# A change to a kernel

A Trainium2 kernel in raw Bass. Each change is traced through the code before it is run; then its result is given, and at the end why.

## The inputs

From the reference program:

~~~python
D_MODEL = 1024
BATCH = 1
SEQ = 256
DEPTH = 2
N_META = 16
BLK = 128
PAD = BLK - N_META
ROPE_THETA = 10000.0
EPS = 1e-6
NEG = -1e30
FOX_HEADS = 8
FOX_DH = 64
MLA_HEADS = 8
MLA_NOPE = 64
MLA_ROPE = 32
MLA_V = 64
MLA_QLORA = 384
MLA_KVLORA = 256
SWA_HEADS = 8
SWA_KV_HEADS = 2
SWA_DH = 64
WINDOW = 128
BRANCH_W = 512
N_BRANCH = 3
SPLIT_SIZES = (
    FOX_HEADS * FOX_DH, FOX_HEADS * FOX_DH, FOX_HEADS * FOX_DH, FOX_HEADS, BRANCH_W,
    MLA_QLORA, MLA_KVLORA, MLA_ROPE, BRANCH_W,
    SWA_HEADS * SWA_DH, SWA_KV_HEADS * SWA_DH, SWA_KV_HEADS * SWA_DH, BRANCH_W,
    N_BRANCH * D_MODEL,
)
N_IN = sum(SPLIT_SIZES)
MIX_W = D_MODEL // 4
N_BRANCH_2 = 4
CHUNK = 64
ROPE_BASE = 10000.0
CONV_K = 4
RET_HEADS = 4
RET_DK = MIX_W // RET_HEADS
RET_DV = MIX_W // RET_HEADS
SSD_HEADS = 4
SSD_P = MIX_W // SSD_HEADS
SSD_N = 128
SSD_GROUPS = 2
SSD_CONV_CH = MIX_W + 2 * SSD_GROUPS * SSD_N
GLA_HEADS = 4
GLA_DK = MIX_W // (2 * GLA_HEADS)
GLA_DV = MIX_W // GLA_HEADS
def setup_inputs(seed=0):
    out = dict(first_inputs(seed))
    for name, value in second_inputs(seed + 1).items():
        if name != "x":
            out[name + "_2"] = value
    return out
def setup_inputs(seed=0):
    import zlib
    import numpy as np
    out = dict(_drawn_inputs(seed))
    spreads = {}
    factors = {'norm_g': 3.106,
     'g_cq': 8.0,
     'g_ckv': 6.299,
     'sinks': 5.607,
     'ret_norm_g_2': 20.437,
     'ssd_conv_b_2': 3.099,
     'ssd_norm_g_2': 11.948,
     'gla_b_alpha_2': 3.5,
     'gla_norm_g_2': 21.0,
     'ml_conv_b_2': 7.532,
     'ml_b_i_2': 64.0,
     'ml_norm_g_2': 22.315,
     'final_norm_g_2': 7.742,
     'ffn_norm_g_2': 6.651}
    for name, (base, spread) in spreads.items():
        noise = np.random.default_rng([zlib.crc32(name.encode()), seed]).standard_normal(out[name].shape)
        drawn = base * np.exp(spread * noise) if base else spread * noise
        out[name] = jnp.asarray(drawn.astype(out[name].dtype))
    for name, factor in factors.items():
        out[name] = (out[name] * factor).astype(out[name].dtype)
    return out
~~~

## The kernel

This version passes the check below. Parts that the changes do not touch are left out, as marked.

~~~python
from contextlib import ExitStack
import numpy as np
import concourse.bass as bass
from concourse import mybir
F32 = mybir.dt.float32
F32R = mybir.dt.float32r
U32 = mybir.dt.uint32
ALU = mybir.AluOpType
ACT = mybir.ActivationFunctionType
AX = mybir.AxisListType
P = 128
D = 1024
KT = D // P
DEPTH = 2
META = 16
# ... lines 16 to 38 left out
def constants():
    f = np.float32
    cols, parts = {}, []
    def put(name, a):
        full = np.zeros((P, a.shape[1]), f)
        full[:a.shape[0]] = a
        at = sum(x.shape[1] for x in parts)
# ... lines 46 to 91 left out
def build(nc, a, consts, out, events):
    ccols, _, c_shared, c_first = constants()
    with ExitStack() as ctx:
# ... lines 95 to 149 left out
        sq = carve(KT, TA)
        rstd = carve(2, TA)
        eps = carve(4)
        cs = carve(c_shared)
        par = carve(80)
        tsc = carve(4, TA)
        asc = carve(4, TA)
        stat = carve(2, 16)
        mark = top[0] = -(-top[0] // 8) * 8
        def const(name, parts=P):
            at, n = ccols[name]
            if at < c_shared:
                return cs[0:parts, at:at + n]
            if at < c_first:
                return cs1[0:parts, at - c_shared:at - c_shared + n]
            return cs2[0:parts, at - c_first:at - c_first + n]
# ... lines 166 to 185 left out
        T = SEQ
# ... lines 187 to 196 left out
        par2 = carve(620)
# ... lines 198 to 219 left out
        ytok = sq.rearrange("p a b -> p (a b)")[:, 0:2 * D].rearrange("p (t d) -> p t d", t=2)
        x2, h2 = x[:, :, META:TA], h[:, :, 0:T]
# ... lines 222 to 256 left out
        htok_f, htok_h = high_places(2, D)
        htok_l = high_places(2, D)[1]
        route = carve(18, 16)
# ... lines 260 to 267 left out
        banks = [ctx.enter_context(nc.psum_tensor(f"bank{i}", [P, 512], F32)) for i in range(8)]
        ACC = banks[0:2]
        SB = banks[2:4]
        TB = banks[4:6]
        XB = banks[6]
# ... lines 273 to 275 left out
        def family(name):
            if name not in sems:
                sems[name] = ctx.enter_context(nc.semaphore(name))
                counts[name] = 0
            return sems[name]
        def sig(name, *key, by=1):
            s = family(name)
            counts[name] += by
            new[(name, *key)] = counts[name]
            value_of[0] = s, counts[name]
            return s, by
        def at(name, *key):
            return family(name), events.get((name, *key), 1)
        w_loaded = [family(f"w_loaded{i}") for i in range(NSLOT)]
        block = ctx.enter_context(nc.Block())
        unit = {}
# ... lines 292 to 301 left out
        def full(eng, *name):
            n = unit[name]
            eng.wait_ge(*at(f"acc_full{n % 2}", *name))
            return ACC[n % 2]
        def free(*name):
            n = unit[name]
            s = family(f"acc_free{n % 2}")
            value_of[0] = s, n // 2 + 1
            return s, 1
        def evacuated(*name):
            n = unit[name]
            return family(f"acc_free{n % 2}"), n // 2 + 1
# ... lines 314 to 320 left out
            def settle(self):
                if self.last:
                    self.eng.wait_ge(*self.last)
        pcol, pcol2, param_dmas = {}, {}, []
# ... lines 325 to 327 left out
        def pc(name, i=0, parts=P, at_=0):
            c, par_ = (pcol1[name][0] + i, par1) if name in pcol1 else (pcol2[name][0] + i, par2)
            return par_[at_:at_ + parts, c:c + 1]
# ... lines 331 to 449 left out
        YB = [*SB, *TB]
# ... lines 451 to 459 left out
        def mlp(pe, l, total):
# ... lines 461 to 471 left out
            for c, (f0, nf) in enumerate(STEPS):
                for f in range(nf):
# ... lines 474 to 479 left out
                    if F == 1:
                        pe.wait_ge(*evacuated("wo2", l, KT - 2))
                        pe.wait_ge(*evacuated("wo2", l, KT - 1))
# ... lines 483 to 489 left out
                    for m, k, i in order:
# ... lines 491 to 496 left out
                        if F == 0 and m == 0 and event:
                            pe.wait_ge(*at(event, ("ffn", l), k))
# ... lines 499 to 505 left out
        def transposes(pe, g):
# ... lines 507 to 513 left out
            for qt, (q0, nq) in enumerate(TT):
                if not q0 and c:
                    continue
                for kt in range(qt + 1):
                    k0, nk = TT[kt]
                    dst = (XB[0:nk, q0:q0 + nq], TB[g % 2][0:nk, q0 - META:q0 - META + nq],
                           TB[g % 2][0:nk, 256:384])[kt]
                    ins = pe.transpose(dst, p[0:nq, c + k0:c + k0 + nk], const("ident", nq)[:, 0:nq])
# ... lines 522 to 549 left out
        def down_tile(d):
            return 3 * d + 6 if d < UPS - 2 else TILES - UPS + d
        def turns(eng, body):
            eng.wait_ge(*at("passes_known"))
            n = eng.value_load(passes[0:1, :], min_val=1, max_val=PASSES)
            with eng.Fori(0, n) as p:
                body(p)
# ... lines 557 to 571 stand in the diff
            sel0, sel1, tri = route[:, 4, 0:8], route[:, 4, 8:16], act_e[:, 0, 0:P]
            gemm(("place", 0), [(tri, sel0)], lambda b: b[:, 0:8])
            gemm(("place", 1), [(const("ones"), sel0), (tri, sel1)], lambda b: b[:, 0:8])
            gemm(("total",), [(const("ones"), sel0), (const("ones"), sel1)], lambda b: b[:, 0:8])
            pe.wait_ge(*evacuated("total"))
            def gather(p, e):
                pe.wait_ge(family("m_pall"), p * EXPERTS + e + 1)
                for j in range(2):
                    for t in range(2):
                        for part in (htok_h, htok_l):
                            ins = pe.matmul((XB, OB)[j][0:CAP, :], pall_r[e % 2][:, t, :], part[:, t, 512 * j:512 * j + 512],
                                            start=(t == 0 and part is htok_h), stop=(t == 1 and part is htok_l))
                    ins.then_inc(family("m_picked"), 1)
            def spread(p, e):
                pe.wait_ge(family("m_picked_out"), p * 2 * EXPERTS + 2 * e + 2)
                for j in range(2):
                    for k in range(4):
                        ins = pe.transpose((XB, OB)[j][:, k * CAP:(k + 1) * CAP],
                                           picked[0:CAP, (4 * j + k) * P:(4 * j + k + 1) * P], const("ident", CAP)[:, 0:CAP])
                    if j:
                        for t in range(2):
                            ins = pe.matmul(OB[0:CAP, 4 * CAP:4 * CAP + 1], pall_f[e % 2][:, t, :],
                                            route[:, 5, 8 * t + e:8 * t + e + 1], start=(t == 0), stop=(t == 1))
                    ins.then_inc(family("m_gathered"), 1)
            def slot_turn(p, e):
                pe.wait_ge(family("m_he"), p * 2 * EXPERTS + min(2 * e + 4, 2 * EXPERTS))
                for t in range(2):
                    ins = pe.transpose(XB[0:CAP, t * P:(t + 1) * P], pall_f[e % 2][:, t, :], const("ident"))
                ins.then_inc(family("m_gt_full"), 1)
            def up(p, g):
# ... lines 602 to 606 left out
                for half in range(2):
# ... lines 608 to 614 left out
                    ins.then_inc(family("m_done"), 1)
# ... lines 616 to 621 left out
            def down(p, d):
# ... lines 623 to 635 left out
                ins.then_inc(family("m_done"), 1)
            def scatter(p, e, r):
# ... lines 638 to 642 left out
                for j in range(2):
                    for part in (ye_h, ye_l):
                        ins = pe.matmul((XB, OB)[r % 2][:, j * T:(j + 1) * T], part[0:CAP, (2 * r + j) * P:(2 * r + j + 1) * P],
                                        gt_r[0:CAP, :], start=(part is ye_h), stop=(part is ye_l))
# ... lines 647 to 672 left out
        def moe_sync(sp):
            def body(p):
                for g in range(UPS + 2):
                    parts = [(g, half) for half in range(2)] if g < UPS else []
                    for s_, j in parts + ([(g - 2, 2)] if g >= 2 else []):
                        n = up_tile(s_, j) if j < 2 else down_tile(s_)
                        sp.wait_ge(family("m_done"), p * TILES + n + 1)
                        sp.dma_start(raw[n % RAW], a["moe"][s_ // HALF, s_ % HALF, j]).then_inc(family(f"m_raw{n % RAW}"), 16)
# ... lines 681 to 690 stand in the diff
                act.wait_ge(family(f"m_raw{n % RAW}"), p * (16 * TILES // RAW) + 16 * (n // RAW + 1))
                act.wait_ge(*tile_done(p, n - HI))
                cp(hi_r[n % HI], raw[n % RAW]).then_inc(family("m_high"), 1)
            def he_high(p, e, j):
                act.wait_ge(family("m_gathered"), p * 2 * EXPERTS + 2 * e + j + 1)
                cp(he_h[e % 2][:, 4 * j:4 * j + 4, :], (XB, OB)[j][:, 0:4 * CAP].rearrange("p (k c) -> p k c", k=4))\
                    .then_inc(family("m_he_high"), 1)
            def picked_out(p, e):
                for j in range(2):
                    act.wait_ge(family("m_picked"), p * 2 * EXPERTS + 2 * e + j + 1)
                    cp(picked[0:CAP, 512 * j:512 * j + 512], (XB, OB)[j][0:CAP, :]).then_inc(family("m_picked_out"), 1)
            def expert_in(p, e):
                he_high(p, e, 0)
                he_high(p, e, 1)
                A(slot_gate[0:CAP, e % 2:e % 2 + 1], OB[0:CAP, 4 * CAP:4 * CAP + 1], ACT.Copy, scale=0.5)\
                    .then_inc(family("m_slot_gate"), 1)
            def y_high(p, e):
                act.wait_ge(*tile_done(p, down_tile(HALF * e + HALF - 1)))
                for j in range(2):
                    cp(ye_h[0:CAP, 512 * j:512 * j + 512], SB[j][0:CAP, :]).then_inc(family("m_y_high"), 1)
            def body(p):
                for s in range(UPS + 2):
# ... lines 713 to 724 left out
                    if 1 <= s <= UPS:
                        act.wait_ge(*tile_done(p, up_tile(s - 1, 1)))
                        A(hid[(s - 1) % 2][0:CAP, 0:T], ACC[(s - 1) % 2][0:CAP, 0:T], ACT.Tanh, scale=0.5)\
                            .then_inc(family("m_tanh"), 1)
                    if c == 0 and e:
                        act.wait_ge(family("m_gt_full"), p * EXPERTS + e)
                        cp(gt_r[0:CAP, :], XB[0:CAP, 0:T]).then_inc(family("m_gt"), 1)
# ... lines 732 to 735 left out
                    if s >= 2:
                        act.wait_ge(family("m_turned"), p * UPS + s - 1)
                        cp(act_h[:, s % 2, :], TB[s % 2][:, 0:2 * CAP]).then_inc(family("m_act_high"), 1)
# ... lines 739 to 741 left out
            turns(act, body)
        def moe_dve(dve, st):
            V = nc.vector
            S3, TS, TTn = V.scalar_tensor_tensor, V.tensor_scalar, V.tensor_tensor
            def both(i):
                return route[:, i, :].rearrange("p (t e) -> p t e", t=2)
            lt, eq, oh1, oh2, sel, gate, pos = both(0), both(1), both(2), both(3), both(4), both(5), both(8)
# ... lines 749 to 757 stand in the diff
                st.settle()
                st(TTn(eq, lt, wide(best), ALU.is_equal))
                st.settle()
                for t in range(2):
                    st(TTn(eq[:, t, :], eq[:, t, :], const("first"), ALU.mult))
                st.settle()
                st(V.tensor_reduce(fm, eq, AX.X, ALU.max))
                st.settle()
                st(TTn(onehot, eq, wide(fm), ALU.is_equal))
                st.settle()
            first_max(m1, oh1)
            st(S3(out=lt, in0=oh1, scalar=NEG, in1=lt, op0=ALU.mult, op1=ALU.add))
            first_max(m2, oh2)
            st(TTn(dd, m2, m1, ALU.subtract), sig("top_diff"))
            st(TS(act_e[:, 0, 0:P], const("segmask")[:, 0:P], 0.0, None, ALU.is_equal))
            st(TTn(sel, oh1, oh2, ALU.add), sig("chosen"))
            for t in range(2):
# ... lines 775 to 781 stand in the diff
            st(V.reciprocal(route[:, 13, 0:2], route[:, 12, 0:2]))
            st.settle()
            st(TTn(route[:, 14, 0:2], route[:, 13, 0:2], route[:, 7, 0:2], ALU.mult))
            st.settle()
            st(TTn(gate, oh1, wide(route[:, 13, 0:2]), ALU.mult))
            st(TTn(eq, oh2, wide(route[:, 14, 0:2]), ALU.mult))
            st.settle()
            st(TTn(gate, gate, eq, ALU.add))
            for t in range(2):
                b = full(dve, "place", t)
                st(TTn(pos[:, t, :], sel[:, t, :], b[:, 0:8], ALU.mult), free("place", t))
            b = full(dve, "total")
            st(V.tensor_reduce(route[:, 15, 0:1], b[:, 0:8], AX.X, ALU.max), free("total"))
            st.settle()
            st(TS(route[:, 15, 1:2], route[:, 15, 0:1], CAP + 0.5, 1.0, ALU.is_gt, ALU.add))
            st(TS(route[:, 15, 2:3], route[:, 15, 0:1], 2 * CAP + 0.5, None, ALU.is_gt))
            st.settle()
            st(TTn(passes, route[:, 15, 1:2], route[:, 15, 2:3], ALU.add), sig("passes_known"))
            assert PASSES == 3
            def low(p, n):
                dve.wait_ge(family("m_high"), p * TILES + n + 1)
                TTn(raw_r[n % RAW], raw[n % RAW], hi_f[n % HI], ALU.subtract).then_inc(family("m_split"), 1)
            def he_low(p, e, j):
# ... lines 805 to 807 left out
                TTn(he_l[e % 2][:, 4 * j:4 * j + 4, :], (XB, OB)[j][:, 0:4 * CAP].rearrange("p (k c) -> p k c", k=4),
                    he_f[e % 2][:, 4 * j:4 * j + 4, :], ALU.subtract).then_inc(family("m_he"), 1)
            def place(p, e):
                if e >= 2:
                    dve.wait_ge(family("m_gt_full"), p * EXPERTS + e - 1)
                for t in range(2):
                    ins = TS(pall_r[e % 2][:, t, :], const("iota"), pos[:, t, e:e + 1], None, ALU.is_equal)
                ins.then_inc(family("m_pall"), 1)
            def y_low(p, e):
                for j in range(2):
                    part = slice(512 * j, 512 * j + 512)
                    dve.wait_ge(family("m_y_high"), p * 2 * EXPERTS + 2 * e + j + 1)
                    TTn(ye_l[0:CAP, part], SB[j][0:CAP, :], ye_f[0:CAP, part], ALU.subtract).then_inc(family("m_y_low"), 1)
            def add(p, e, r):
                dve.wait_ge(family("m_scattered"), p * 4 * EXPERTS + 4 * e + r + 1)
                v = x2[:, 2 * r:2 * r + 2, :]
                TTn(v, (XB, OB)[r % 2][:, :].rearrange("p (j c) -> p j c", j=2), v, ALU.add).then_inc(family("m_added"), 1)
            def body(p):
# ... lines 826 to 864 left out
                TS(pos, pos, -float(CAP), None, ALU.add).then_inc(family("m_moved"), 1)
# ... lines 866 to 868 left out
            V.memset(route[:, 16, 1:2], 0.0).then_inc(*sig("moe_added"))
        fresh = []
        @block.tensor
        def _(pe):
            def open_group(name):
                n = unit[name] = len(unit)
                if n >= 2:
                    old = next(k for k, v in unit.items() if v == n - 2)
                    pe.wait_ge(*evacuated(*old))
                return ACC[n % 2]
            def gemm(name, mms, out, chunk=None):
                bank = open_group(name)
                key = fresh.pop() if fresh else None
                for i, (lhsT, rhs) in enumerate(mms):
                    if key is not None:
                        pe.wait_ge(*at("h_ready", key, i))
                    ins = pe.matmul(out(bank), lhsT, rhs, start=(i == 0), stop=(i == len(mms) - 1))
                ins.then_inc(*sig(f"acc_full{unit[name] % 2}", *name))
                if chunk is not None:
                    last_use[chunk] = (f"acc_full{unit[name] % 2}", *name)
# ... lines 889 to 904 left out
            def gemm3(name, ch, c0, m, operands, out, slots=tuple(range(KT)), key=None, src=(hh, hl)):
# ... lines 906 to 910 left out
                bank = open_group(name)
# ... lines 912 to 930 left out
            def gemm3_two(names, ch, cols, m, lo, n, key, src=(hh, hl), between=None):
# ... lines 932 to 936 left out
                two = [open_group(name) for name in names]
                kinds = ((high, src[0], "h_high"), (low, src[0], None), (high, src[1], "h_ready"))
                for part in ((0, 1), (2,)):
                    if part == (2,) and between:
                        between()
                    for name, bank, c0 in zip(names, two, cols):
# ... lines 943 to 949 left out
                        if part == (2,):
                            ins.then_inc(*sig(f"acc_full{unit[name] % 2}", *name))
# ... lines 952 to 958 left out
            def total(bank, key, acc, n):
                pe.wait_ge(*at("squares_added", key, bank is OB))
                pe.matmul(bank[:, 0:n], const("ones"), acc[:, 0:n], start=True, stop=True)\
                    .then_inc(*sig("sum_full", bank is OB, key))
            def square_sum(bank, key, k, n, lo=0, weights=None):
                pe.wait_ge(*at("squares", key, k))
                ins = pe.matmul(bank[:, lo:n], weights(k) if weights else const("ones"), sq[:, k, lo:n],
                                start=(k == 0), stop=(k == KT - 1))
                if k == KT - 1:
                    ins.then_inc(*sig("sum_full", bank is OB, key))
# ... lines 969 to 977 left out
            for j in range(KT):
                bank = open_group(("xt", j))
# ... lines 980 to 982 left out
                ins.then_inc(*sig(f"acc_full{j % 2}", "xt", j))
            def rope2(name):
                pe.wait_ge(*evacuated(*name))
                gemm(("rot", *name), [(const("rot64"), asc[:, rope_tile(name), 0:T])], lambda b: b[:, 0:T])
            def sum_squares(name, key, n, weights=None):
                bank = open_group(name)
# ... lines 989 to 992 left out
                ins.then_inc(*sig(f"acc_full{unit[name] % 2}", *name))
                fresh.append(key)
            for l in range(DEPTH):
# ... lines 996 to 1027 left out
                for j in range(4):
# ... lines 1029 to 1031 left out
                    if j == 1:
                        if l == 0:
                            pe.wait_ge(*at("tables1"))
                        pe.wait_ge(*evacuated("kr", l))
                        gemm(("krr", l), [(const("rot32", 32)[:, 0:32], asc[0:32, 3, :])], lambda b: b[0:32, 0:TA])
                        pe.wait_ge(*evacuated("cq", l, 4))
# ... lines 1038 to 1042 left out
                def rope_group(name, m, mat, lo=m0):
                    pe.wait_ge(*evacuated(*name))
# ... lines 1045 to 1077 left out
                pe.wait_ge(*evacuated("mv", l, 2))
# ... lines 1079 to 1122 left out
            def norm2(key):
                sum_squares(("ss2", key), key, T)
            win = a["w_in_2"]
            for l in range(DEPTH):
# ... lines 1127 to 1170 left out
                def alpha():
                    pe.wait_ge(*evacuated("ga", l))
# ... lines 1173 to 1186 left out
                bank = open_group(("rt", l))
                for t in range(2):
                    ins = pe.transpose(bank[:, 68 * t:68 * t + 68], rows[0:68, t * P:(t + 1) * P], const("ident", 68)[:, 0:68])
                ins.then_inc(*sig(f"acc_full{unit['rt', l] % 2}", "rt", l))
                pe.wait_ge(*at("conv_ready", l, 1))
                for t in range(2):
                    bank = open_group(("sxt", l, t))
                    for j in range(2):
                        ins = pe.transpose(bank[:, j * P:(j + 1) * P], conv[:, j, t * P:(t + 1) * P], const("ident"))
                    ins.then_inc(*sig(f"acc_full{unit['sxt', l, t] % 2}", "sxt", l, t))
# ... lines 1197 to 1214 left out
                for k, (mat, feature_tiles) in enumerate(NORMS):
                    gemm(("ssm", l, k), [(const(mat), squ[:, t, :]) for t in feature_tiles], lambda b: b[:, 0:T])
                gate_units(3)
                for n in range(4):
                    ch = split_pieces(a["w_branch_2"][l, n], 2, D, (0, 512, D))
                    for j in range(KT):
                        feat3(("br2", l, n, j), ch, j * P, P, T, slots=(2 * n, 2 * n + 1),
                              key=None if j else ("branch2", l, n))
                for j in range(KT):
# ... lines 1224 to 1252 stand in the diff
                if n >= NSLOT:
                    sp.wait_ge(*at(*last_use[n - NSLOT]))
                for o, k, c, src in chunks[n]:
                    sp.dma_start(wring[n % NSLOT][:, o:o + k * c].rearrange("p (k c) -> p k c", k=k), src)\
                        .then_inc(*sig(f"w_loaded{n % NSLOT}", n, by=16))
            def mlp_step(c):
                f0, nf = STEPS[c]
                if c >= 3:
                    sp.wait_ge(*at("mlp_down", c - 3))
                lo, hi = f0 * P, (f0 + nf) * P
                for m, w in enumerate((a["ffn_w1_2"], a["ffn_w3_2"])):
                    sp.dma_start(mring[c % 3][:, 2048 * m:2048 * m + KT * nf * P].rearrange("p (k c) -> p k c", k=KT),
                                 w[0][:, lo:hi].rearrange("(k p) c -> p k c", p=P)).then_inc(*sig(f"mlp_w13_{c % 3}", c, by=16))
                sp.dma_start(mring[c % 3][:, 4096:4096 + nf * D].rearrange("p (k c) -> p k c", k=nf),
# ... lines 1267 to 1269 left out
            sp.dma_start(cs[:, 0:P], consts[:, 0:P]).then_inc(*sig("tables", by=16))
            sp.dma_start(xs[0:META, 0:D], a["meta_tokens"]).then_inc(*sig("x_loaded", 0, by=16))
            for t in range(2):
                sp.dma_start(xs[:, (t + 1) * D:(t + 2) * D], a["x"][0, t * P:(t + 1) * P, :])\
# ... lines 1274 to 1276 left out
            for n in range(mid):
                if n == 1:
                    sp.dma_start(cs[:, P:c_shared], consts[:, P:c_shared]).then_inc(*sig("tables_rest", by=16))
                if n == params2_from[0]:
                    sp.wait_ge(*at("o_full", 12 * DEPTH - 1))
                    sp.wait_ge(*at("y_ready", 12 * DEPTH - 1))
                ring_chunk(n)
                if n >= params2_from[0]:
                    for dst, src in later[:6]:
                        sp.dma_start(dst, src, allow_slow_non_contiguous=True)\
# ... lines 1287 to 1289 left out
            sp.wait_ge(*at("mix_done", 0))
            for c in range(12):
                if c == 2:
                    sp.wait_ge(*at("up1", 1))
                    for i in range(2):
                        sp.wait_ge(*at("raw_moved", i))
                mlp_step(c)
            sp.wait_ge(*at("up1", NF - 1))
            for n in range(mid, len(chunks)):
                ring_chunk(n)
# ... lines 1300 to 1306 stand in the diff
        @block.gpsimd
        def _(pool):
            pl = Steps(pool, "pool_own")
            pl(pool.memset(eps[:, 0:1], EPS))
            pl.settle()
            pl(pool.memset(eps[:, 1:2], EPS * EPS))
            pl.settle()
            for i, n in ((2, 384), (3, 256)):
                pl(pool.memset(eps[:, i:i + 1], EPS * n / D))
                pl.settle()
            pl(pool.memset(stat[:, :, :], 0.0))
# ... lines 1318 to 1343 left out
        def _(act):
            A, cp = nc.scalar.activation, nc.scalar.copy
# ... lines 1346 to 1356 left out
            def high_parts(until, done=None):
                while high_no[0] < until and (done is None or freed_by(high_no[0]) <= done):
# ... lines 1359 to 1368 left out
                    cp(high, raw).then_inc(*sig("w_high", i))
# ... lines 1370 to 1374 left out
            def follow(*name):
                full(act, *name)
                cast_before[name] = high_no[0]
                if tile_use[tile_of[name]][1:] == name:
                    ahead(*name)
            def high_tile(key, k, src, slot, n, lo=0):
                st.settle()
                cp(hh[:, slot, lo:n], src[:, lo:n]).then_inc(*sig("h_high", key, k))
            def high_h(key, n):
                for k in range(KT):
                    act.wait_ge(*at("h_raw", key, k))
                    cp(hh[:, k, 0:n], h[:, k, 0:n]).then_inc(*sig("h_high", key, k))
# ... lines 1387 to 1397 left out
            def raw_and_square(key, raw, gain, src, k, n):
                if k == 0:
                    st(A(stat[0:1, 1, 14:15], eps[0:1, 0:1], ACT.Sqrt))
                if raw is not None:
                    st(A(raw[1][:, k, 0:n], src[:, k, 0:n], ACT.Identity, scale=pc(gain, k)), sig("h_high", key, k))
                st(A(sq[:, k, 0:n], src[:, k, 0:n], ACT.Square), sig("squares", key, k))
            def root_of_sum(bank, key, slot, n, least=0):
                act.wait_ge(*at("sum_full", bank is OB, key))
# ... lines 1406 to 1410 left out
            for l in range(DEPTH):
                if l == 0:
                    act.wait_ge(*at("norm_gains", 0))
                for k in range(KT):
# ... lines 1415 to 1418 left out
                    act.wait_ge(*(evacuated("wo", l - 1, k) if l else evacuated("xt", k)))
# ... lines 1420 to 1425 left out
                def high_some(tiles):
                    for k in tiles:
                        act.wait_ge(*at("h_raw", l, k))
                        cp(hh[:, k, :], h[:, k, :]).then_inc(*sig("h_high", l, k))
# ... lines 1430 to 1446 left out
                for nm, dst, lo in (("fq", qf, m0), ("fk", kf, 0)):
# ... lines 1448 to 1455 left out
                    if nm == "fq":
                        act.wait_ge(*evacuated("ff", l))
# ... lines 1458 to 1512 left out
                for i in range(24):
# ... lines 1514 to 1521 left out
                    for t, (t0, nt) in list(enumerate(TT))[m0 > 0:]:
                        n = t0 + nt
                        st(A(sm[g % 2][0:nt, c:c + n], sm[g % 2][0:nt, c:c + n], ACT.Exp, scale=sc,
                             bias=s_[0:nt, 3 + t:4 + t], accum_out=s_[0:nt, 6 + t:7 + t]),
# ... lines 1526 to 1551 left out
            def raw_mix(l):
                if l == 0:
                    act.wait_ge(*at("mix_gains_ready"))
                for k in range(KT):
# ... lines 1556 to 1559 left out
                    act.wait_ge(*(at("mlp_added", 0, k) if l else evacuated("wo", DEPTH - 1, k)))
# ... lines 1561 to 1563 left out
            def norm2(key, ready, group=None, least=0, then=None):
                squares(key, x2, T, ready, group, then=then)
                if group:
                    root_of_sum(XB, key, 0, T, least)
                else:
                    root(("ss2", key), 0, D, T, least)
# ... lines 1570 to 1577 left out
            for l in range(DEPTH):
# ... lines 1579 to 1584 left out
                def high_some(tiles):
                    for k in tiles:
                        act.wait_ge(*at("h_raw", ("mix", l), k))
                        cp(hh[:, k, 0:T], h[:, k, 0:T]).then_inc(*sig("h_high", ("mix", l), k))
# ... lines 1589 to 1627 left out
                act.wait_ge(*evacuated("mf", l))
                act.wait_ge(*evacuated("al", l))
# ... lines 1630 to 1644 left out
                st(A(rowe[0:4, :], rowb[32:36, :], ACT.Exp, scale=-1.0), sig("rowe_ready", l))
                gate_tanh(GATES_BEFORE[1])
                for i in range(12):
                    g = 12 * l + i
                    if i >= 4:
                        act.wait_ge(*at("seg_arg", g))
                        st(A(seg[g % 2][:, :], seg[g % 2][:, :], ACT.Exp), sig("seg_exp", g))
                    gate_tanh(1)
                gate_tanh(1)
                for n in range(9):
                    if n < 8:
                        act.wait_ge(*at("level_arg", l, n + 1))
                        st(A(lx[(n + 1) % 2], lx[(n + 1) % 2], ACT.Exp), sig("level_exp", l, n + 1))
                    gate_tanh(GATES_LEVEL[n])
                act.wait_ge(*at("o2_done", l))
                st(A(squ, o2, ACT.Square), sig("o_squares", l))
                gate_tanh(2)
                for k in range(7):
                    name = ("ssm", l, k)
                    b = full(act, *name)
                    st(A(roots[:, k, :], b[:, 0:T], ACT.Ln, bias=eps[:, 0:1], scale=1.0 / (256 if k == 2 else 64)),
                       free(*name))
                st.settle()
                st(A(roots, roots, ACT.Exp, scale=-0.5), sig("roots_ready", l))
                gate_tanh(3)
                def up_high(F, m):
# ... lines 1671 to 1679 left out
                    st(cp(high, raw), sig("up_high", F, m))
# ... lines 1681 to 1684 left out
                def high_merged2(j):
                    act.wait_ge(*at("merged2", l, j))
                    high_tile(("merged2", l), j, sq[:, j, 0:T], j, T)
                for n in range(4):
                    for j in range(KT):
                        follow("br2", l, n, j)
                        if n == 3 and 1 <= j < 7:
# ... lines 1692 to 1708 stand in the diff
                    st.settle()
                    st(cp(hh[:, :, 0:T], raw3[0]), sig("raw_moved", 0))
                    act.wait_ge(*at("h_ready", ("ffn", l), KT - 1))
                    st(cp(hl[:, :, 0:T], raw3_lf), sig("raw_moved", 1))
                    for F in range(NF):
                        act.wait_ge(*at("up_scaled", F))
                        st(A(tanh3[F % 2], hid[F % 2], ACT.Tanh, scale=0.5), sig("up_tanh", F))
                        if F + NHIGH < NF:
                            up_high(F + NHIGH, 0)
# ... lines 1718 to 1728 stand in the diff
            st = Steps(dve, "dve_own")
            dve.wait_ge(*at("memory_set"))
            fg, fw = (par1[:, pcol1[name][0]:pcol1[name][0] + 8] for name in ("final_g", "final_w"))
            def raw_low(key, raw, gain, src, k, n):
                dve.wait_ge(*at("h_high", key, k))
                st(V.scalar_tensor_tensor(out=raw[2][:, k, 0:n], in0=src[:, k, 0:n], scalar=pc(gain, k),
                                          in1=raw[0][:, k, 0:n], op0=ALU.mult, op1=ALU.subtract), sig("h_ready", key, k))
            def add_square(key, k, n, done=None):
                dve.wait_ge(*at("squares", key, k))
                if k:
                    st.settle()
                    st(V.tensor_tensor(sq[:, 0, 0:n], sq[:, 0, 0:n], sq[:, k, 0:n], ALU.add),
                       sig("squares_added", done or key, False) if k == KT - 1 else None)
            def add_weighted(k):
                dve.wait_ge(*at("squares", ("mix_raw", 0), k))
                w = pc("final_w", k)
                if k == 0:
                    st(V.tensor_scalar(tsc[:, 0, 0:T], sq[:, 0, 0:T], w, None, ALU.mult))
                    return
                st.settle()
                st(V.scalar_tensor_tensor(out=tsc[:, 0, 0:T], in0=sq[:, k, 0:T], scalar=w, in1=tsc[:, 0, 0:T], op0=ALU.mult,
                                          op1=ALU.add), sig("squares_added", ("mix", 0), False) if k == KT - 1 else None)
                st(V.tensor_tensor(sq[:, 0, 0:T], sq[:, 0, 0:T], sq[:, k, 0:T], ALU.add),
                   sig("squares_added", ("mix", 0), True) if k == KT - 1 else None)
            for j in range(KT):
                b = full(dve, "xt", j)
                st(V.tensor_copy(x[:, j, :], b[:, 0:TA]), free("xt", j))
# ... lines 1756 to 1758 left out
            def normalise(root, slot, gcol, src, dst, tiles, done, n=TA, d0=0, lo=0, then=None):
                dve.wait_ge(*root)
                st.settle()
                st(V.reciprocal(rstd[:, slot, d0 + lo:n], rstd[:, slot, d0 + lo:n]))
                st.settle()
                for i, k in enumerate(tiles):
                    st(V.scalar_tensor_tensor(out=dst[:, k, lo:n - d0], in0=src[:, k, d0 + lo:n], scalar=pc(gcol, i),
# ... lines 1766 to 1770 left out
            def low_tile(key, k, src, slot, n, lo=0):
                dve.wait_ge(*at("h_high", key, k))
                st(V.tensor_tensor(hl[:, slot, lo:n], src[:, lo:n], hf[:, slot, lo:n], ALU.subtract), sig("h_ready", key, k))
            def low_h(key, k, n):
                dve.wait_ge(*at("h_high", key, k))
                st(V.tensor_tensor(hl[:, k, 0:n], h[:, k, 0:n], hf[:, k, 0:n], ALU.subtract), sig("h_ready", key, k))
# ... lines 1777 to 1806 left out
            for l in range(DEPTH):
# ... lines 1808 to 1846 left out
                st(V.tensor_tensor_scan(tsc[0:8, 2, :], const("ones", 8)[:, 0:1].broadcast_to((8, TA)),
                                        tsc[0:8, 3, :], 0.0, ALU.mult, ALU.add))
# ... lines 1849 to 1965 left out
                for n in range(3):
                    for j in range(KT):
                        b = ready("br", l, n, j)
                        if n == 0 and j == 0:
                            dve.wait_ge(*evacuated("g", l, 23))
# ... lines 1971 to 2002 left out
            S3, TS, TTn = V.scalar_tensor_tensor, V.tensor_scalar, V.tensor_tensor
# ... lines 2004 to 2010 left out
            def norm2(key, g, out_sig, then=None, summed=True):
                dve.wait_ge(*(at("root_done", 0, key) if summed else evacuated("ss2", key)))
                st.settle()
                st(V.reciprocal(rstd[:, 0, 0:T], rstd[:, 0, 0:T]))
                st.settle()
                for k in range(KT):
                    st(S3(out=h2[:, k, :], in0=x2[:, k, :], scalar=pc(g, k), in1=rstd[:, 0, 0:T], op0=ALU.mult,
                          op1=ALU.mult), out_sig(k))
                if then:
                    for k in range(KT):
                        then(k)
# ... lines 2022 to 2033 left out
            def conv_sum(l, j):
                src, nm, jj = (xbc[:, j, :], "ssd", j) if j < 6 else (mqk[:, j - 6, :], "ml", j - 6)
                dve.wait_ge(*(evacuated("xbc", l, j) if j < 6 else evacuated("mqk", l, jj)))
# ... lines 2037 to 2046 left out
                st(V.tensor_tensor_scan(dst, const("ones")[n0:n1_, 0:1].broadcast_to((n1_ - n0, T)), src, 0.0,
                                        ALU.mult, op))
# ... lines 2049 to 2071 left out
            for l in range(DEPTH):
# ... lines 2073 to 2091 left out
                dve.wait_ge(*evacuated("gq", l))
                st(TTn(gla_q, gla_q, rstd[:, 0, 0:T], ALU.mult))
                low_after("gk", l)
                dve.wait_ge(*evacuated("gk", l))
# ... lines 2096 to 2249 left out
                for m, (nm, k0) in enumerate((("ret", 0), ("ssd", 2), ("gla", 3), ("ml", 5))):
                    for p in range(2):
# ... lines 2252 to 2255 left out
                        st(S3(out=dst, in0=o2[:, j, :], scalar=pc(f"{nm}_g{l}", p), in1=roots[:, k, :], op0=ALU.mult,
                              op1=ALU.mult), sig("y2_ready", l, m) if m == 1 and p else None)
                        if m != 1:
                            st.settle()
                            st(S3(out=zs2[:, j, :], in0=zs2[:, j, :], scalar=1.0 if m == 3 else 0.0, in1=dst,
# ... lines 2261 to 2263 left out
                def low_merged2(j):
                    low_tile(("merged2", l), j, sq[:, j, 0:T], j, T)
                low_gates(3)
                st.settle()
                for n in range(4):
                    for j in range(KT):
                        b = ready("br2", l, n, j)
                        if n == 0 and j == 0:
                            dve.wait_ge(*evacuated("g2", l, 31))
                        st.settle()
                        dst = sq[:, j, 0:T] if n == 0 else tsc[:, j % 4, 0:T]
                        st(S3(out=dst, in0=gates2[:, n * 8 + j, :], scalar=1.0, in1=b[:, 0:T], op0=ALU.add,
                              op1=ALU.mult), free("br2", l, n, j))
                        if n:
                            st.settle()
                            st(TTn(sq[:, j, 0:T], sq[:, j, 0:T], dst, ALU.add),
# ... lines 2280 to 2285 left out
                st(V.tensor_copy(stat[0:1, 0, 14:15], stat[0:1, 0, 13:14]), sig("mix_done", l))
                for j in range(KT):
                    b = ready("wo2", l, j)
                    st(S3(out=x2[:, j, :], in0=b[:, 0:T], scalar=0.5, in1=x2[:, j, :], op0=ALU.mult, op1=ALU.add),
                       free("wo2", l, j))
                    low_after("wo2", l, j)
                    if l == 0:
                        for k in range(max(j - 1, 0), j if j < KT - 1 else KT):
                            raw_low(("ffn", l), raw3, f"ffn_g{l}", x2, k, T)
                            if k == KT - 1:
                                low_up(0, 1)
# ... lines 2297 to 2304 stand in the diff
                    dve.wait_ge(*at("root_done", 0, ("ffn", l)))
                    st.settle()
                    st(V.reciprocal(rstd[:, 0, 0:T], rstd[:, 0, 0:T]))
                    for F in range(NF):
                        u1, u3 = (b_[:, 0:T] for b_ in UB[F % 2])
                        dve.wait_ge(*at("up0", F))
                        st.settle()
                        st(TTn(hid[F % 2], u1, rstd[:, 0, 0:T], ALU.mult), sig("up_scaled", F))
                        dve.wait_ge(*at("up1", F))
                        st(S3(out=hid[2 + F % 2], in0=u3, scalar=0.5, in1=rstd[:, 0, 0:T], op0=ALU.mult, op1=ALU.mult),
# ... lines 2315 to 2317 left out
                        st(S3(out=actb[:, F, :], in0=tanh3[F % 2], scalar=1.0, in1=hid[F % 2], op0=ALU.add, op1=ALU.mult))
# ... lines 2319 to 2321 left out
                            low_up(F + NHIGH, 0)
                            low_up(F + NHIGH, 1)
                    low_until(phase_end[2] + AHEAD)
                    dve.wait_ge(*at("mlp_down", 11))
                    st(V.tensor_copy(stat[0:1, 0, 14:15], stat[0:1, 0, 13:14]), sig("ffn_done"))
                    for j in range(KT):
                        st(TTn(x2[:, j, :], YB[j // 2][:, (j % 2) * T:(j % 2 + 1) * T], x2[:, j, :], ALU.add),
# ... lines 2329 to 2335 stand in the diff
    from concourse.bass_utils import run_bass_kernel_spmd
    arrays = {name: np.ascontiguousarray(v) for name, v in inputs.items()}
    arrays["consts"] = constants()[1]
    w1, w3, w2 = (arrays.pop(f"moe_w{i}_2")[0] for i in (1, 3, 2))
    moe = np.empty((EXPERTS, HALF, 3, P, 2048), np.float32)
    for m, w in enumerate((w1, w3)):
        v = w.reshape(EXPERTS, 2, 4, P, HALF, 2 * P).transpose(0, 4, 1, 3, 2, 5)
        moe[:, :, 0:2].reshape(EXPERTS, HALF, 2, P, 4, 2, 2 * P)[:, :, :, :, :, m] = v
    moe[:, :, 2] = w2.reshape(EXPERTS, HALF, 2, P, D).transpose(0, 1, 3, 2, 4).reshape(EXPERTS, HALF, P, 2 * D)
# ... lines 2345 to 2349 left out
    for _ in range(2):
# ... lines 2351 to 2353 left out
        out = nc.dram_tensor("out_y", (1, SEQ, D), F32, kind="ExternalOutput").ap()
# ... lines 2355 to 2357 left out
~~~

## The check

Each version is built for the chip and then run in the instruction-level simulator with its race detector on. The run must end, and the outputs must be finite and agree with the reference within bounds. A version can fail by a data race, a semaphore race, a deadlock, NaN or inf, wrong values, a read of memory that it has not written, or a refusal by the build. The simulator fills memory that was never written with NaN and refuses most reads of bytes that still belong to an earlier tile. The race detector takes semaphore waits and drains, with what follows from them, as order. Queue order serves between TensorE's matmuls and transposes, except in the row-tile case below; on another engine it does not order a compute instruction's write after an earlier compute instruction's read, whatever the distance. It also counts as data races, when nothing orders them, two engines on one PSUM bank and 32-partition quadrant, reads included; two matmuls from different row tiles of one tiling mode into one bank and quadrant; and two Pool instructions in which different Q7 cores both read or both write the same 16 partitions, the cores being counted from each operand's start partition. A wait on an engine's compute instruction covers its earlier compute instructions. Most reads of SBUF or PSUM bytes last written under another tensor's name are refused, padding included.

## Change 1, to the kernel above

~~~diff
--- before.py
+++ after.py
@@ -557,15 +557,28 @@
             return n
         def tile_done(p, n):
             return family("m_done"), p * TILES + n + 1 + RAW
+        def gained(k):
+            return (asc, tsc)[k // 4][:, k % 4, 0:T]
+        token_root, token_scale = route[:, 17, 8:10], route[:, 17, 10:12]
         def moe_pe(pe, gemm, open_group):
+            two = [open_group(("logit", t)) for t in range(2)]
+            for k in range(KT):
+                pe.wait_ge(*at("gained", k))
+                c = pcol2["router"][0] + 8 * k
+                for t in range(2):
+                    ins = pe.matmul(two[t][:, 0:8], gained(k)[:, t * P:(t + 1) * P], par2[:, c:c + 8],
+                                    start=(k == 0), stop=(k == KT - 1))
+                    if k == KT - 1:
+                        ins.then_inc(*sig(f"acc_full{unit['logit', t] % 2}", "logit", t))
+            pe.sem_inc(family("m_done"), 1)
+            pe.wait_ge(*at("squares_added", ("ffn", 1), False))
             for t in range(2):
-                gemm(("logit", t), [(h2[:, k, t * P:(t + 1) * P], par2[:, pcol2["router"][0] + 8 * k:pcol2["router"][0] + 8 * k + 8])
-                                    for k in range(KT)], lambda b: b[:, 0:8])
-            pe.sem_inc(family("m_done"), 1)
+                ins = pe.matmul(XB[:, t:t + 1], sq[:, 0, t * P:(t + 1) * P], const("ones")[:, 0:1], start=True, stop=True)
+            ins.then_inc(*sig("token_sums", 0))
             for t in range(2):
                 for c in range(2):
                     for k in range(4):
-                        ins = pe.transpose(YB[2 * t + c][:, k * P:(k + 1) * P], h2[:, 4 * c + k, t * P:(t + 1) * P],
+                        ins = pe.transpose(YB[2 * t + c][:, k * P:(k + 1) * P], gained(4 * c + k)[:, t * P:(t + 1) * P],
                                            const("ident"))
                     ins.then_inc(*sig("htok_full", t, c))
             pe.wait_ge(*at("chosen"))
@@ -681,10 +694,14 @@
             turns(sp, body)
         def moe_act(act):
             A, cp = nc.scalar.activation, nc.scalar.copy
+            act.wait_ge(*at("token_sums", 0))
+            A(token_root, XB[:, 0:2], ACT.Sqrt, bias=eps[:, 0:1], scale=1.0 / D).then_inc(*sig("token_root", 0))
+            act.wait_ge(*at("token_scale", 0))
             for t in range(2):
                 for c in range(2):
                     act.wait_ge(*at("htok_full", t, c))
-                    cp(htok_h[:, t, 512 * c:512 * c + 512], YB[2 * t + c][:, :]).then_inc(*sig("htok_high", t, c))
+                    A(htok_h[:, t, 512 * c:512 * c + 512], YB[2 * t + c][:, :], ACT.Identity, scale=token_scale[:, t:t + 1])\
+                        .then_inc(*sig("htok_high", t, c))
             act.wait_ge(*at("top_diff"))
             A(route[:, 7, 0:2], route[:, 6, 0:2], ACT.Exp).then_inc(*sig("top_exp"))
             def high(p, n):
@@ -749,9 +766,12 @@
             m1, m2, dd, fm = route[:, 9, 0:2], route[:, 10, 0:2], route[:, 6, 0:2], route[:, 11, 0:2]
             def wide(v):
                 return v.unsqueeze(2).broadcast_to((P, 2, 8))
+            dve.wait_ge(*at("token_root", 0))
+            st(V.reciprocal(token_scale, token_root), sig("token_scale", 0))
+            st.settle()
             for t in range(2):
                 b = full(dve, "logit", t)
-                st(V.tensor_copy(lt[:, t, :], b[:, 0:8]), free("logit", t))
+                st(TS(lt[:, t, :], b[:, 0:8], token_scale[:, t:t + 1], None, ALU.mult), free("logit", t))
             def first_max(best, onehot):
                 st.settle()
                 st(V.tensor_reduce(best, lt, AX.X, ALU.max))
@@ -775,7 +795,8 @@
                 for c in range(2):
                     part = slice(512 * c, 512 * c + 512)
                     dve.wait_ge(*at("htok_high", t, c))
-                    st(TTn(htok_l[:, t, part], YB[2 * t + c][:, :], htok_f[:, t, part], ALU.subtract))
+                    st(S3(out=htok_l[:, t, part], in0=YB[2 * t + c][:, :], scalar=token_scale[:, t:t + 1],
+                          in1=htok_f[:, t, part], op0=ALU.mult, op1=ALU.subtract))
             dve.wait_ge(*at("top_exp"))
             st(TS(route[:, 12, 0:2], route[:, 7, 0:2], 1.0, None, ALU.add))
             st.settle()
@@ -1224,29 +1245,30 @@
                     if j % 2 == 0:
                         ch = split_chunk(a["w_out_2"], l, j * P, (j + 2) * P)
                     feat3(("wo2", l, j), ch, j % 2 * P, P, T, key=None if j else ("merged2", l))
-                    if j and l:
-                        square_sum(XB, ("ffn", l), j - 1, T)
-                if l:
-                    square_sum(XB, ("ffn", l), KT - 1, T)
                 phase_end.append(len(tiles))
                 if l:
                     pe.sem_inc(family("m_done"), RAW - 1)
-                    fresh.append(("ffn", l))
                 if l == 0:
                     chunks_before_ffn[0] = len(chunks)
                     splits_before_ffn[0] = len(splits)
                     mlp(pe, l, total)
                 else:
                     moe_pe(pe, gemm, open_group)
-            norm2(("final",))
-            fresh.pop()
-            pe.wait_ge(*at("y_normalised"))
+            for k in range(KT):
+                if k % 4 == 0:
+                    pe.wait_ge(*at("last_squares", k // 4))
             for t in range(2):
-                for c in range(2):
-                    bank = open_group(("yt", t, c))
+                for k in range(KT):
+                    ins = pe.matmul(XB[:, t:t + 1], sq[:, k, t * P:(t + 1) * P], const("ones")[:, 0:1],
+                                    start=(k == 0), stop=(k == KT - 1))
+            ins.then_inc(*sig("token_sums", 1))
+            for c in range(2):
+                pe.wait_ge(*at("last_gained", c))
+                for t in range(2):
                     for k in range(4):
-                        ins = pe.transpose(bank[:, k * P:(k + 1) * P], h2[:, 4 * c + k, t * P:(t + 1) * P], const("ident"))
-                    ins.then_inc(*sig(f"acc_full{unit['yt', t, c] % 2}", "yt", t, c))
+                        ins = pe.transpose(YB[2 * t + c][:, k * P:(k + 1) * P], h2[:, 4 * c + k, t * P:(t + 1) * P],
+                                           const("ident"))
+                    ins.then_inc(*sig("y_turned", t, c))
         @block.sync
         def _(sp):
             def ring_chunk(n):
@@ -1300,7 +1322,7 @@
             moe_sync(sp)
             for t in range(2):
                 for c in range(2):
-                    sp.wait_ge(*evacuated("yt", t, c))
+                    sp.wait_ge(*at("y_scaled", t, c))
                     sp.dma_start(out[0, t * P:(t + 1) * P, 512 * c:512 * c + 512], ytok[:, t, 512 * c:512 * c + 512])\
                         .then_inc(*sig("out_stored", by=16))
             sp.wait_ge(*at("out_stored"))
@@ -1692,17 +1714,20 @@
                             high_merged2(j - 1)
                 high_merged2(6)
                 high_merged2(7)
-                if l:
-                    norm2(("ffn", l), lambda k: evacuated("wo2", l, k), lambda k: ("wo2", l, k))
-                else:
-                    for k in range(KT):
-                        full(act, "wo2", l, k)
-                        if k < KT - 1:
-                            follow("wo2", l, k)
-                        act.wait_ge(*evacuated("wo2", l, k))
+                for k in range(KT):
+                    full(act, "wo2", l, k)
+                    if l or k < KT - 1:
+                        follow("wo2", l, k)
+                    act.wait_ge(*evacuated("wo2", l, k))
+                    if l:
+                        c = pcol2["ffn_g1"][0] + k
+                        st(A(gained(k), x2[:, k, :], ACT.Identity, scale=par2[:, c:c + 1]), sig("gained", k))
+                        raw_and_square(("ffn", l), None, None, x2, k, T)
+                    else:
                         raw_and_square(("ffn", l), raw3, f"ffn_g{l}", x2, k, T)
                         if 5 <= k < KT - 1:
                             up_high(0, k - 5)
+                if l == 0:
                     up_high(1, 0)
                     up_high(1, 1)
                     root_of_sum(TB[1], ("ffn", l), 0, T)
@@ -1718,11 +1743,18 @@
                             up_high(F + NHIGH, 1)
                     act.wait_ge(*at("up1", NF - 1))
             moe_act(act)
-            norm2(("final",), lambda k: at("moe_added"))
-            for t in range(2):
-                for c in range(2):
-                    b = full(act, "yt", t, c)
-                    cp(ytok[:, t, 512 * c:512 * c + 512], b[:, :]).then_inc(*free("yt", t, c))
+            st(A(stat[0:1, 1, 14:15], eps[0:1, 0:1], ACT.Sqrt))
+            act.wait_ge(*at("moe_added"))
+            st(A(sq[:, 0:4, 0:T], x2[:, 0:4, :], ACT.Square), sig("last_squares", 0))
+            for k in range(4):
+                st(A(h2[:, k, :], x2[:, k, :], ACT.Identity, scale=pc("final_g2", k)), sig("last_gained", 0) if k == 3 else None)
+            act.wait_ge(*at("token_sums", 1))
+            st(A(token_root, XB[:, 0:2], ACT.Sqrt, bias=eps[:, 0:1], scale=1.0 / D), sig("token_root", 1))
+            act.wait_ge(*at("token_scale", 1))
+            for c in range(2):
+                act.wait_ge(*at("y_turned", 0, c))
+                st(A(ytok[:, 0, 512 * c:512 * c + 512], YB[c][:, :], ACT.Identity, scale=token_scale[:, 0:1]),
+                   sig("y_scaled", 0, c))
         @block.vector
         def _(dve):
             V = nc.vector
@@ -2297,8 +2329,9 @@
                             add_square(("ffn", l), k, T)
                         if j == KT - 2:
                             low_up(0, 0)
-                if l:
-                    norm2(("ffn", l), f"ffn_g{l}", lambda k: sig("h_ready", ("ffn", l), k))
+                    else:
+                        for k in range(max(j - 1, 0), j if j < KT - 1 else KT):
+                            add_square(("ffn", l), k, T)
                 if l == 0:
                     low_up(1, 0)
                     low_up(1, 1)
@@ -2329,7 +2362,18 @@
                            sig("mlp_added", 0, j))
                 else:
                     moe_dve(dve, st)
-            norm2(("final",), "final_g2", lambda k: sig("y_normalised"), summed=False)
+            dve.wait_ge(*at("moe_added"))
+            st(TTn(sq[:, 4:8, 0:T], x2[:, 4:8, :], x2[:, 4:8, :], ALU.mult), sig("last_squares", 1))
+            for k in range(4, KT):
+                st(TS(h2[:, k, :], x2[:, k, :], pc("final_g2", k), None, ALU.mult),
+                   sig("last_gained", 1) if k == KT - 1 else None)
+            dve.wait_ge(*at("token_root", 1))
+            st(V.reciprocal(token_scale, token_root), sig("token_scale", 1))
+            st.settle()
+            for c in range(2):
+                dve.wait_ge(*at("y_turned", 1, c))
+                st(TS(ytok[:, 1, 512 * c:512 * c + 512], YB[2 + c][:, :], token_scale[:, 1:2], None, ALU.mult),
+                   sig("y_scaled", 1, c))
         return new
 def kernel(**inputs):
     import concourse.bacc as bacc
~~~

### Trace

1. The diff, hunk by hunk.
- Helpers: `gained(k)` is `asc` slot k for k 0..3 and `tsc` slot k-4 for 4..7. `token_root` is `route[:, 17, 8:10]` and `token_scale` is `route[:, 17, 10:12]`.
- `moe_pe`: the logits come from `gained` into both ACC banks; token sums go into `XB[:, 0:2]`; the transposes read `gained`.
- `moe_act`: Sqrt of XB, then a scaled copy of YB into `htok_h`.
- `moe_dve`: reciprocal, scaled logits, scaled low part.
- PE tail: ffn square sums on XB removed; new final sums and transposes, with families `last_squares`, `token_sums`, `last_gained`, `y_turned`.
- SP: waits `y_scaled` in place of the `yt` evacuations.
- ACT wo2 loop: writes `gained` and the squares. ACT tail: half the squares, half the gains, token t=0 outputs.
- DVE: `add_square` for l=1. DVE tail: the other half, and t=1 outputs.

2. Are the new wo2 loops free of a cycle? DVE at l=1 runs `range(max(j - 1, 0), j if j < KT - 1 else KT)`: j=0 gives nothing, j=1 gives k=0, j=4 gives 3, j=7 gives 6 and 7. At j=1 it needs `squares` 0, which ACT issues after `evacuated("wo2", 1, 0)`, signalled by DVE at j=0. At j=7 both squares follow evacuations already issued. No cycle in the printed lines. The body of `ahead` is left out.

3. Does `gained` overwrite live data? `tsc` was last used as `dst` in br2, written and read by DVE before wo2 tile 0 is evacuated. ACT waits for `evacuated("wo2", l, k)`, and a wait covers earlier DVE instructions. The last layer-1 readers of `asc` are left out. Both operands of the ACT instruction are SBUF with a `[P, 1]` scale, which is legal.

4. Is the split sum right? `add_square` folds k=1..7 into `sq[:, 0]` with a settle before each and signals `("squares_added", ("ffn", 1), False)` at k=7, the key that PE waits for. PE then writes `XB[:, 0:1]` and `XB[:, 1:2]`, each with `start=True`. By the Trainium skill's PSUM page, `first_mm` clears the written bits of the bank and not its data, so column 0 survives column 1's start. ACT reads XB after `token_sums` 0; the next XB writer, `gather`, waits for `m_pall`, which DVE issues after its own wait for `token_root` 0. Ordered.

5. The logits. `open_group` for the two names waits for the evacuations of wo2 tiles 6 and 7. The groups accumulate in separate ACC banks, so interleaving k=0..7 clears nothing of the other. DVE multiplies `b[:, 0:8]` by `token_scale` after `st.settle()`. Scaling after the product gives the same logits. `fresh` is no longer filled, so `gemm(("place", 0), ...)` pops nothing. It closes.

6. `pe.sem_inc(family("m_done"), 1)` now precedes the reads of `sq[:, 0]` and of `gained` by the transposes. Does the `raw` slot it releases share bytes with `sq`, `tsc` or `asc`? The carving of `raw` is left out, so this stays open and carries no finding.

7. `htok`: ACT writes the high part from YB, DVE waits for `htok_high` and then reads the same bank. That order keeps the two engines off one bank. The `scalar_tensor_tensor` has one PSUM input, which is allowed.

8. The tail, squares. ACT issues `sig("last_squares", 0)` on the square of `x2[:, 0:4]`; DVE issues `sig("last_squares", 1)` on the square of `x2[:, 4:8]`. Which semaphore does each raise? `sig(name, *key)` calls `family(name)`, and `sems` is indexed by `name` alone. Both raise the one semaphore `last_squares`. The scalar block is traced first, so `counts` gives key 0 the value 1 and key 1 the value 2.

9. PE runs `if k % 4 == 0: pe.wait_ge(*at("last_squares", k // 4))`: at k=0 a wait for 1, at k=4 a wait for 2. Can DVE's increment meet the wait for 1? ACT waits for `moe_added` and then squares; DVE waits for `moe_added` and then squares. Neither waits for the other before its signal. `st(A(stat[0:1, 1, 14:15], ...))` on ACT orders nothing across engines. So DVE may finish first, making the value 1 while ACT still writes `sq[:, 0:4]`. The wait for 1 is met by either of two unordered increments, and nothing in the printed code separates them.

10. Does the later wait rescue it? Both waits stand before the first sum matmul, since the `for k` loop with the waits ends before `for t in range(2)`. At value 2 both increments have landed, so the data of `sq` is safe when it is read. The ambiguity of the wait for 1 remains as a semaphore fault even so.

11. `last_gained` has the same shape: ACT signals key 0 (value 1) at k=3, DVE signals key 1 (value 2) at k=7. PE waits for 1 at c=0 and then transposes `h2[:, 0..3]`. Here DVE's increment can open the gate. Does another wait order ACT's `h2` writes? The square's signal precedes them, so it does not cover them. These reads can be real data races too, but they come later than step 9's wait.

12. `y_scaled` again: ACT signals (0, 0) and (0, 1) as 1 and 2, DVE signals (1, 0) and (1, 1) as 3 and 4, in one family. SP waits for 1 and stores `ytok[:, 0, 0:512]`; DVE's first increment can meet that while ACT has not written the half.

13. Other tail accesses. `ytok` lies over `sq` flat 0..2047. ACT writes it after `token_sums` 1, and DVE after `token_root` 1, which ACT signals after that same wait, so PE's reads of `sq` are over. `YB[c]` is read by ACT and `YB[2 + c]` by DVE, separate banks. `y_turned` and `token_sums` are raised by PE only, `token_root` by ACT only and `token_scale` by DVE only, so those counts are unambiguous.

14. Weighing. Steps 2 to 5, 7 and 13 show no fault in the printed lines; step 6 cannot be settled. Steps 8 to 12 give three families raised by ACT and DVE with no order between them, each with a wait below the full count. The first met is PE's wait for `last_squares` at 1, which either engine's increment can satisfy on any schedule where both are pending. The data races behind `last_gained` and `y_scaled` follow it. The forecast is a semaphore race at the `last_squares` wait.

Verdict before the run: it fails with a semaphore race (chance of passing: 6 in 100).

### Result

The version failed with a semaphore race.

~~~text
SemaphoreRace: PE (I-17202) waits for semaphore $168 last_squares >= 1, which can be met by DVE (I-29901) (incremented it to 1) and also by Activation (I-23678) (incremented it to 2): on hardware the wait may pass after either.
~~~

## Trying a fix

Step 9 found this: PE I-17202 waits for `last_squares` >= 1, and DVE I-29901 (to 1) or Activation I-23678 (to 2) can meet it. The families of steps 11 and 12 share the slip. Each engine needs its own semaphore in all three.

~~~diff
--- before.py
+++ after.py
@@ -1257,5 +1257,5 @@
             for k in range(KT):
                 if k % 4 == 0:
-                    pe.wait_ge(*at("last_squares", k // 4))
+                    pe.wait_ge(*at(f"last_squares{k // 4}"))
             for t in range(2):
                 for k in range(KT):
@@ -1264,5 +1264,5 @@
             ins.then_inc(*sig("token_sums", 1))
             for c in range(2):
-                pe.wait_ge(*at("last_gained", c))
+                pe.wait_ge(*at(f"last_gained{c}"))
                 for t in range(2):
                     for k in range(4):
@@ -1323,5 +1323,5 @@
             for t in range(2):
                 for c in range(2):
-                    sp.wait_ge(*at("y_scaled", t, c))
+                    sp.wait_ge(*at(f"y_scaled{t}", c))
                     sp.dma_start(out[0, t * P:(t + 1) * P, 512 * c:512 * c + 512], ytok[:, t, 512 * c:512 * c + 512])\
                         .then_inc(*sig("out_stored", by=16))
@@ -1746,7 +1746,7 @@
             st(A(stat[0:1, 1, 14:15], eps[0:1, 0:1], ACT.Sqrt))
             act.wait_ge(*at("moe_added"))
-            st(A(sq[:, 0:4, 0:T], x2[:, 0:4, :], ACT.Square), sig("last_squares", 0))
+            st(A(sq[:, 0:4, 0:T], x2[:, 0:4, :], ACT.Square), sig("last_squares0"))
             for k in range(4):
-                st(A(h2[:, k, :], x2[:, k, :], ACT.Identity, scale=pc("final_g2", k)), sig("last_gained", 0) if k == 3 else None)
+                st(A(h2[:, k, :], x2[:, k, :], ACT.Identity, scale=pc("final_g2", k)), sig("last_gained0") if k == 3 else None)
             act.wait_ge(*at("token_sums", 1))
             st(A(token_root, XB[:, 0:2], ACT.Sqrt, bias=eps[:, 0:1], scale=1.0 / D), sig("token_root", 1))
@@ -1755,5 +1755,5 @@
                 act.wait_ge(*at("y_turned", 0, c))
                 st(A(ytok[:, 0, 512 * c:512 * c + 512], YB[c][:, :], ACT.Identity, scale=token_scale[:, 0:1]),
-                   sig("y_scaled", 0, c))
+                   sig("y_scaled0", c))
         @block.vector
         def _(dve):
@@ -2364,8 +2364,8 @@
                     moe_dve(dve, st)
             dve.wait_ge(*at("moe_added"))
-            st(TTn(sq[:, 4:8, 0:T], x2[:, 4:8, :], x2[:, 4:8, :], ALU.mult), sig("last_squares", 1))
+            st(TTn(sq[:, 4:8, 0:T], x2[:, 4:8, :], x2[:, 4:8, :], ALU.mult), sig("last_squares1"))
             for k in range(4, KT):
                 st(TS(h2[:, k, :], x2[:, k, :], pc("final_g2", k), None, ALU.mult),
-                   sig("last_gained", 1) if k == KT - 1 else None)
+                   sig("last_gained1") if k == KT - 1 else None)
             dve.wait_ge(*at("token_root", 1))
             st(V.reciprocal(token_scale, token_root), sig("token_scale", 1))
@@ -2374,5 +2374,5 @@
                 dve.wait_ge(*at("y_turned", 1, c))
                 st(TS(ytok[:, 1, 512 * c:512 * c + 512], YB[2 + c][:, :], token_scale[:, 1:2], None, ALU.mult),
-                   sig("y_scaled", 1, c))
+                   sig("y_scaled1", c))
         return new
 def kernel(**inputs):
~~~

Each of the six families now has one raising engine, so its count names one instruction: 1 for each square and gain signal, 1 and 2 for each `y_scaled` family. The patch adds three semaphores; with `last_squares` at $168 the 256 likely suffice. The remaining risk is a fault that the first message hid. A pass is more likely than not. Chance of passing: 80 in 100.

The patched version passed the check.

The run confirms that no race is left for the check, in the simulator only, since the patched version was not run on a chip. The patch cures the fault: in each of the three pairs a count now names one engine's work. It adds no order between ACT and DVE and gives up none of the split, at the price of three semaphores. A semaphore for each engine was not strictly needed in all three: on `last_squares` PE could have waited for 2 alone, which leaves no increment uncounted (not run). No hunk ran alone, so the `last_gained` and `y_scaled` mends are not proven singly.

## Why change 1 failed

A wait for at least a count needs every increment that it does not count, and that could meet it in place of a counted one, ordered after the wait or after the counted ones; this is a rule of the check's semaphores. Before the change PE waited for `y_normalised`, raised by DVE alone, and SP for the `yt` evacuations, raised by ACT.

On a chip the reported wait alone would do no damage, but the sharing in `last_gained` and `y_scaled` could give wrong values (not run). The Trainium skill's overview of the architecture says that the engines run in parallel and synchronize only through semaphores.

The trace in hindsight. The forecast before the run was right. Steps 8 and 9 decided it. Step 10 rightly separates the ambiguous wait from the data in `sq`, which the second wait protects. Steps 11 and 12 name further faults of the same kind; the patched version has neither, since those families are split as well. Steps 3 and 6 rested on left-out lines, the last readers of `asc` and the carving of `raw`. The patched version keeps the early `m_done` increment and the writes of `gained`, so the pass closes both doubts for the check, though not for a chip.

To carry over. When work that signals a keyed semaphore is split between two engines, check whether the key selects a semaphore or only a count, and whether every increment that a wait does not count is ordered after the wait or after the increments that it counts.
